# A change to a kernel

A Trainium2 kernel in raw Bass. Each change is traced through the code before it is run; then its result is given, and at the end why.

## The inputs

From the reference program:

~~~python
D_MODEL = 1024
BATCH = 1
SEQ = 1024
DEPTH = 1
DEC_BATCH = 8
DEC_SEQ = 1
PAST_LEN = 2048
PAGE_SIZE = 128
N_HEADS = 8
N_KV_HEADS = 2
GQA = N_HEADS // N_KV_HEADS
HEAD_DIM = 64
NSA_WIDTH = N_HEADS * HEAD_DIM
KV_WIDTH = 2 * N_KV_HEADS * HEAD_DIM
N_GATES = 3 * N_HEADS
CMP_LEN = 32
CMP_STRIDE = 16
CMP_RATIO = CMP_LEN // CMP_STRIDE
SEL_BLOCK = 64
N_SELECT = 16
WINDOW = 512
Q_BLOCK = 128
SSM_WIDTH = D_MODEL - NSA_WIDTH
SSM_GROUP = 16
SSM_GROUPS = SSM_WIDTH // SSM_GROUP
SSM_STATE = 64
MIX_WIDTH = NSA_WIDTH + SSM_WIDTH
IN_WIDTH = NSA_WIDTH + 3 * KV_WIDTH + N_GATES + SSM_WIDTH
D_FF = (D_MODEL * 11 // 4 + 127) // 128 * 128
CONV_W = 3
EPS = 1e-6
NEG = -1e30
BIG = 1e30
kernel_name = 'nsa_s5_hybrid_convffn_step'
~~~

The reference program's inputs, by name, type and shape:

~~~text
x_prompt: float32 [1, 1024, 1024]
x_sample: float32 [8, 1, 1024]
cache_kv_cmp: float32 [1, 160, 128, 2, 2, 64]
cache_kv_sel: float32 [1, 160, 128, 2, 2, 64]
cache_kv_win: float32 [1, 8, 512, 2, 2, 64]
state_ssm_re: float32 [1, 8, 32, 64]
state_ssm_im: float32 [1, 8, 32, 64]
state_ffn_conv: float32 [1, 8, 2, 5632]
page_table: int32 [8, 16]
norm_mix: float32 [1, 1024]
w_in: float32 [1, 1024, 1816]
pe_cmp: float32 [1, 2, 32, 64]
w_cmp: float32 [1, 2, 32, 64, 64]
ssm_a_re: float32 [1, 32, 64]
ssm_a_im: float32 [1, 32, 64]
ssm_log_dt: float32 [1, 32]
ssm_b_re: float32 [1, 32, 64, 16]
ssm_b_im: float32 [1, 32, 64, 16]
ssm_c_re: float32 [1, 32, 16, 64]
ssm_c_im: float32 [1, 32, 16, 64]
ssm_d: float32 [1, 512]
w_glu: float32 [1, 512, 1024]
b_glu: float32 [1, 1024]
w_out: float32 [1, 1024, 1024]
norm_ffn: float32 [1, 1024]
w_up: float32 [1, 1024, 5632]
conv_w: float32 [1, 3, 5632]
conv_b: float32 [1, 5632]
w_down: float32 [1, 2816, 1024]
norm_final: float32 [1024]
~~~

## The kernel

This version passes the check below. Parts that the changes do not touch are left out, as marked.

~~~python
import concourse.bass as bass
from concourse import mybir
F32 = mybir.dt.float32
F32R = mybir.dt.float32r
BF16 = mybir.dt.bfloat16
I32 = mybir.dt.int32
U32 = mybir.dt.uint32
ALU = mybir.AluOpType
ACT = mybir.ActivationFunctionType
AX = mybir.AxisListType
P = 128
D_MODEL = 1024
SEQ = 1024
NB = 8
TOK = SEQ + NB
TG = TOK // 3
KD = D_MODEL // P
NT = SEQ // P
# ... lines 19 to 38 left out
DFF = 2816
NF = DFF // P
# ... lines 41 to 50 left out
def plan(nc, k):
# ... lines 52 to 60 left out
    k.ones, o = at("ones", [P, P], F32, o)
# ... lines 62 to 67 left out
    k.ccol, o = at("ccol", [P, 4, 2 * NF], F32, o)
    k.gates, o = at("gates", [P, NT + 1, NGATE], F32, o)
    k.stat, o = at("stat", [P, 4, NT + 1], F32, o)
# ... lines 71 to 83 left out
def stage_load(nc, k):
# ... lines 85 to 88 left out
    k.crow, o = at("crow", [2 * NF, 4, P], F32, o)
    k.square, o = at("square", [P, 2, D_MODEL], F32, o)
    mean = Mean(nc, "mix")
# ... lines 92 to 99 left out
    with nc.Block() as block:
# ... lines 101 to 107 left out
        def _(pool):
            pool.memset(k.ident[:], 0.0).then_inc(const_made, 1)
            pool.memset(k.ones[:], 1.0)
# ... lines 111 to 124 left out
            pool.affine_select(out=k.seen_cmp[:], in_=k.ones[:, 0:64], compare_op=ALU.is_ge, fill=0.0,
                               base=-31, pattern=[[-SUB, 64]], channel_multiplier=1).then_inc(const_made, 1)
        @block.scalar
        def _(act):
            for n, v in enumerate((k.dram["norm_mix"][0], k.dram["norm_ffn"][0], k.dram["norm_final"], k.dram["b_glu"][0])):
# ... lines 130 to 133 left out
            act.wait_ge(mean.cleared, 1)
            for t in range(NT):
# ... lines 136 to 138 left out
                act.activation(k.square[:, 0], k.xtok[:, t], ACT.Square, scale=D_MODEL ** -0.5, accum_out=k.stat[:, 0, t:t + 1]
                               ).then_inc(mean.summed, 1)
                act.wait_ge(mean.summed, t + 1)
            act.wait_ge(x_loaded[1], 32)
            act.activation(k.square[0:NB, 1], k.xs[:], ACT.Square, scale=D_MODEL ** -0.5, accum_out=k.stat[0:NB, 0, NT:NT + 1]
                           ).then_inc(mean.summed, 1)
            mean.root(k, act)
            act.wait_ge(vt_ready, 1)
            act.activation(k.vcol[:], k.ps[:, 1, 0:32], ACT.Copy)
            act.activation(k.ccol[:], k.ps[:, 1, 32:32 + 8 * NF].rearrange("p (a b) -> p a b", a=4), ACT.Copy)
        @block.tensor
        def _(pe):
# ... lines 151 to 168 left out
            for n in range(4):
                mm = pe.transpose(k.ps[:, 1, 32 + 2 * NF * n:32 + 2 * NF * (n + 1)], k.crow[:, n],
                                  k.ident[0:2 * NF, 0:2 * NF])
            mm.then_inc(vt_ready, 1)
        @block.vector
        def _(dve):
            dve.memset(k.stat[:], 1.0).then_inc(mean.cleared, 1)
# ... lines 176 to 181 left out
            dve.wait_ge(mean.summed, NT + 1)
            mean.invert(k, dve)
class Mean:
    def __init__(self, nc, tag):
        self.cleared = nc.alloc_semaphore(f"cleared_{tag}") if tag == "mix" else None
        self.squared = nc.alloc_semaphore(f"squared_{tag}") if tag != "mix" else None
        self.summed = nc.alloc_semaphore(f"summed_{tag}")
        self.inverted = nc.alloc_semaphore(f"inverted_{tag}")
    def square(self, k, act, sq, d):
        if d >= 2:
            act.wait_ge(self.summed, d - 1)
        act.activation(sq[:, d % 2], k.xT[:, d], ACT.Square, scale=D_MODEL ** -0.5).then_inc(self.squared, 1)
    def sum(self, k, pe, sq, d):
        pe.wait_ge(self.squared, d + 1)
        for t in range(NT + 1):
            n = P if t < NT else NB
            mm = pe.matmul(k.ps[0:n, 3, t * KD + d:t * KD + d + 1], sq[:, d % 2, t * P:t * P + n], k.ones[:, 0:1],
                           start=True, stop=True)
        mm.then_inc(self.summed, 1)
    def gather(self, k, dve):
        dve.wait_ge(self.summed, KD)
        dve.tensor_reduce(k.stat[:, 0, 0:NT], k.ps[:, 3, 0:NT * KD].rearrange("p (t d) -> p t d", d=KD), AX.X, ALU.add)
        dve.tensor_reduce(k.stat[0:NB, 0, NT:NT + 1], k.ps[0:NB, 3, NT * KD:(NT + 1) * KD], AX.X, ALU.add
                          ).then_inc(self.inverted, 1)
        dve.wait_ge(self.inverted, 1)
        self.invert(k, dve, 1)
    def invert(self, k, dve, before=0):
        dve.tensor_scalar(k.stat[:, 1], k.stat[:, 0], EPS, None, ALU.add).then_inc(self.inverted, 1)
        dve.wait_ge(self.inverted, before + 1)
        dve.reciprocal(k.stat[:, 2], k.stat[:, 1]).then_inc(self.inverted, 1)
        self.done = before + 2
    def root(self, k, act, done=2):
        act.wait_ge(self.inverted, done)
        return act.activation(k.stat[:, 3], k.stat[:, 2], ACT.Sqrt)
class PooledMean(Mean):
    def __init__(self, nc, tag):
        super().__init__(nc, tag)
        self.pooled = nc.alloc_semaphore(f"pooled_{tag}")
        self.rooted = nc.alloc_semaphore(f"rooted_{tag}")
    def square(self, k, act, sq, d):
        if d >= 2:
            act.wait_ge(self.pooled, max(1, d - 2))
        act.activation(sq[:, d % 2], k.xT[:, d], ACT.Square, scale=D_MODEL ** -0.5).then_inc(self.squared, 1)
    def pool(self, pool, sq, total, d):
        pool.wait_ge(self.squared, d + 1)
        if d >= 2:
            pool.wait_ge(self.pooled, d - 1)
        pool.tensor_tensor(total[:], sq[:, 0] if d == 1 else total[:], sq[:, d % 2], ALU.add).then_inc(self.pooled, 1)
    def sum(self, k, pe, sq, total, m):
        if m == 0:
            pe.wait_ge(self.pooled, KD - 2)
        else:
            pe.wait_ge(self.squared, KD)
        x = (total[:], sq[:, (KD - 1) % 2])[m]
        for t in range(NT + 1):
            n = P if t < NT else NB
            mm = pe.matmul(k.ps[0:n, 3, 2 * t + m:2 * t + m + 1], x[:, t * P:t * P + n], k.ones[:, 0:1], start=True, stop=True)
        mm.then_inc(self.summed, 1)
    def gather(self, k, dve):
        dve.wait_ge(self.summed, 2)
        dve.tensor_reduce(k.stat[:, 0, 0:NT], k.ps[:, 3, 0:2 * NT].rearrange("p (t d) -> p t d", d=2), AX.X, ALU.add)
        dve.tensor_reduce(k.stat[0:NB, 0, NT:NT + 1], k.ps[0:NB, 3, 2 * NT:2 * NT + 2], AX.X, ALU.add).then_inc(self.inverted, 1)
        dve.wait_ge(self.inverted, 1)
        self.invert(k, dve, 1)
    def root(self, k, act, done=2):
        super().root(k, act, done).then_inc(self.rooted, 1)
class TailMean(Mean):
    POOLED = 5
# ... lines 250 to 255 stand in the diff
            act.wait_ge(self.pooled, max(1, d - self.POOLED))
        act.activation(sq[:, d % self.POOLED], k.xT[:, d], ACT.Square, scale=D_MODEL ** -0.5).then_inc(self.squared, 1)
    def pool(self, pool, sq, total):
        for d in range(1, self.POOLED):
            pool.wait_ge(self.squared, d + 1)
# ... lines 261 to 280 stand in the diff
        super().root(k, act, 3).then_inc(self.rooted, 1)
class Scaling:
    def __init__(self, nc, k, tag, gain, place):
        self.gain, self.k = gain, k
        self.factor, _ = k.at(f"factor_{tag}", [P, TOK], F32, place)
        self.spread = nc.alloc_semaphore(f"spread_{tag}")
        self.kept = nc.alloc_semaphore(f"factor_kept_{tag}")
        self.normed = nc.alloc_semaphore(f"normed_{tag}")
    def multiply(self, pe):
        k = self.k
        for t in range(NT + 1):
            n = P if t < NT else NB
            mm = pe.matmul(k.ps[:, 4 + t // 4, t % 4 * P:t % 4 * P + n], k.stat[0:n, 3, t:t + 1].broadcast_to([n, P]),
                           k.ident[0:n, 0:n], start=True, stop=True)
        mm.then_inc(self.spread, 1)
    def keep(self, act):
        act.wait_ge(self.spread, 1)
        act.activation(self.factor[:], self.k.ps[:, 4:7, :].rearrange("p a n -> p (a n)")[:, 0:TOK], ACT.Copy).then_inc(self.kept, 1)
    def scale(self, dve, a):
        k = self.k
        if a == 0:
            dve.wait_ge(self.kept, 1)
        dve.scalar_tensor_tensor(k.mixT[:, a], k.xT[:, a], k.vcol[:, self.gain + a:self.gain + a + 1], self.factor[:],
                                 ALU.mult, ALU.mult).then_inc(self.normed, 1)
def stage_project(nc, k):
    at = k.at
    hT = k.mixT
    k.w_kvg, o = at("w_kvg", [P, KD, KVG], F32, k.off_tmp)
    k.w_qu, o = at("w_qu", [P, KD, NSAW], F32, o)
    wv = k.dram["w_in"][0].rearrange("(k p) n -> p k n", p=P)
    w_q = nc.alloc_semaphore("w_q")
    w_kv = nc.alloc_semaphore("w_kv")
    projected = nc.alloc_semaphore("projected")
    left_act = nc.alloc_semaphore("left_act")
    left_dve = nc.alloc_semaphore("left_dve")
    rows_out = nc.alloc_semaphore("rows_out")
    cmp_out = nc.alloc_semaphore("cmp_out")
    k.cmp_rows_stored = (cmp_out, 16 * NT)
    k.stores.append(k.cmp_rows_stored)
    n_rows_out = [0]
    NQ = NSAW // P
    BT_FILLS, KK_FILLS = 8, 4
    JOBS = [("q", b) for b in range(NQ)] + [("kv", t) for t in range(NT + 1)] + [("u", t) for t in range(CH + 1)]
    BT_JOBS = {("kv", 2 + x): (2 * x, 2 * x + 1) for x in range(BT_FILLS // 2)}
    KK_JOBS = {("u", x): x for x in range(KK_FILLS)}
    SHORT_JOB, C_JOB = ("q", 1), ("q", 3)
    KVH = KVG // 2
    scaling = Scaling(nc, k, "mix", 0, k.off_u)
    plan_early(nc, k)
    k.x_kept = nc.dram_tensor("x_kept", (P, KD * TOK), F32, kind="Internal").ap()
    k.x_spilled = nc.alloc_semaphore("x_spilled")
    ldt_in = nc.alloc_semaphore("p_in")
# ... lines 333 to 363 left out
    with nc.Block() as block:
        @block.sync
        def _(sp):
# ... lines 367 to 373 left out
            for n, c in enumerate((k.dram["ssm_c_re"], k.dram["ssm_c_im"])):
                sp.dma_start(k.Cin[:, n], c[0].rearrange("g c p -> c g p")).then_inc(c_in, 16)
            for n, b in enumerate((k.dram["ssm_b_re"], k.dram["ssm_b_im"])):
# ... lines 377 to 384 left out
            def rows_to(dst, src, stored=rows_out):
                n_rows_out[0] += 16 * (stored is rows_out)
                sp.dma_start(dst, src).then_inc(stored, 16)
            outs = [k.dram["p_kv_cmp"], k.dram["p_kv_sel"], k.dram["p_kv_win"]]
            for t in range(NT):
# ... lines 390 to 394 left out
                for n, out in enumerate(outs):
# ... lines 396 to 404 left out
            for n, out in enumerate((k.dram["s_kv_cmp"], k.dram["s_kv_sel"], None)):
                dst = k.dram["s_kv_win"][0, :, WIN - 1] if out is None else out[0, :, 0]
# ... lines 407 to 424 left out
        def _(pe):
            scaling.multiply(pe)
            for j, (kind, t) in enumerate(JOBS):
# ... lines 428 to 452 left out
                if (kind, t) == SHORT_JOB:
                    pe.wait_ge(params, 1)
                    for n, q in enumerate(SHORT):
# ... lines 456 to 489 left out
        def leave(eng, copy, half, left, after):
            for j, (kind, t) in enumerate(JOBS):
# ... lines 492 to 522 left out
        def _(act):
            scaling.keep(act)
# ... lines 525 to 527 left out
            act.activation(k.PA[:, MAG], k.PA[:, X], ACT.Exp).then_inc(sined, 1)
# ... lines 529 to 551 left out
        def _(dve):
# ... lines 553 to 568 left out
            def angles():
                dve.wait_ge(sined, 1)
                for dst, a in ((X, ARE), (TH, AIM)):
                    ins = dve.tensor_tensor(t(dst).rearrange("j (g p) -> j g p", g=2), t(a).rearrange("j (g p) -> j g p", g=2),
                                            bc(k.ldt[:], 2, PS), ALU.mult)
                    if dst == X:
# ... lines 575 to 704 left out
DT, X, MAG, TH, COS, SIN, ABR, ABI, FR, FI, DEN, ZR, T0, T1, T2, ARE, AIM = range(17)
# ... lines 706 to 752 left out
def stage_compress(nc, k):
# ... lines 754 to 761 left out
    k.late, o = at("late", [HD, 2, NKV, 2, P], F32, o)
# ... lines 763 to 778 left out
    with nc.Block() as block:
# ... lines 780 to 798 left out
        def _(pe):
            def turn(j, f, n):
# ... lines 801 to 823 left out
            for F in range(FILLS * (NB + 1) + LAG):
                j, f = divmod(F, FILLS)
                if j <= NB:
# ... lines 827 to 833 left out
                    turn(j, f, width.get(j, P))
# ... lines 835 to 860 left out
        def _(act):
# ... lines 862 to 865 left out
            def shift(j, n):
# ... lines 867 to 869 left out
                act.activation(k.late[:, j % 2, :, :, 0:n],
# ... lines 871 to 874 left out
        def _(dve):
# ... lines 876 to 881 left out
            def combine(j, n):
                dve.wait_ge(shifted, j + 1)
                if j == 0:
                    link(dve.tensor_tensor(k.cbias[:], k.ps[0:HD, 4, NSUBP:2 * P:P], k.late[:, 0, 0, :, NSUBP + 1], ALU.add))
                    n = NSUBP
                for c in range(4):
                    x, h = c // 2, c % 2
                    first = k.ps[0:HD, 4 + 2 * (j % 2) + h, x * P:x * P + n - 1]
                    last = k.late[:, j % 2, h, x, 1:n]
# ... lines 891 to 899 left out
def stage_attend(nc, k):
# ... lines 901 to 925 left out
    k.top, o = at("top", [P, 2, BRANCHES, GQA], F32, o)
# ... lines 927 to 984 left out
    added = nc.alloc_semaphore("a_added")
# ... lines 986 to 1001 left out
    k.attend_sems = [v_turned, v_kept, gated, k_turned, k_upper, k_first, k_rest, v_copied, g_copied, k2_rows, k2_const, kc_upper, kc_split, minus_made, masked,
                     v_set, q_rest, q_upper, looked, reduced, scored, powered, valued, kept, turned, weighed, added, grow_in, gates_out,
                     a_link, lanes_made, s_const, *unit_in, s_turned, s_kept, s_scored, s_taken, s_valued, s_topped, s_powered, s_weighed]
    GROUPS = [(i, kvh) for i in range(NT) for kvh in range(NKV)]
    def q_of(g):
        i, kvh = GROUPS[g]
        return k.qT[:, GQA * kvh:GQA * (kvh + 1), i * P:i * P + P]
    def blocks_of(i):
        return [list(range(i + 1)), list(range(max(0, i - WIN // P), i + 1)), [0]]
    def looks_of(i):
        out = []
        for br, bl in enumerate(blocks_of(i)):
            n = GQA if br == CMP else max(1, 4 // len(bl))
            cut = len(bl) if len(bl) <= 4 else (len(bl) + 1) // 2
            for h in range(0, GQA, n):
                out.append((br, h, n, 0, cut))
                if cut < len(bl):
                    out.append((br, h, n, cut, len(bl)))
        return out
    ORDER = [("split", 0), ("split", 1)] + [("look", 0, *s) for s in looks_of(0)] + [("merge", 0), ("turn", 0)]
    for g, (i, kvh) in enumerate(GROUPS):
        nxt = [("look", g + 1, *s) for s in looks_of(GROUPS[g + 1][0])] if g + 1 < len(GROUPS) else []
        sel, win, _ = blocks_of(i)
        n_scores, n_looks, scores, looks = len(sel) + len(win), len(nxt), 0, 0
        for br, bl in ((SEL, sel), (WINDOW, win)):
            for n, b in enumerate(bl):
                ORDER.append(("score", g, br, b))
                scores += 1
                while looks * n_scores < n_looks * scores:
                    ORDER.append(nxt[looks])
                    looks += 1
                if g and br == SEL:
                    if n == 0:
                        ORDER.append(("out", g - 1, SEL))
                    if n == max(0, len(bl) - 2):
                        ORDER.append(("value", g - 1, CMP))
                if g and br == WINDOW:
                    if n == min(1, len(bl) - 1):
                        ORDER.append(("out", g - 1, WINDOW))
            if g and br == SEL:
                ORDER.append(("out", g - 1, CMP))
                ORDER.append(("value", g - 1, WINDOW))
        ORDER.append(("score", g, CMP, 0))
        if g + 1 < len(GROUPS):
            ORDER += [("merge", g + 1), ("turn", g + 1)]
        if g + 2 < len(GROUPS):
            ORDER.append(("split", g + 2))
        ORDER.append(("value", g, SEL))
    END = len(GROUPS) - 1
    ORDER += [("out", END, SEL), ("value", END, CMP), ("out", END, CMP), ("value", END, WINDOW), ("out", END, WINDOW)]
    SCORES = [step[1:] for step in ORDER if step[0] == "score"]
    VALUES = [step[1:] for step in ORDER if step[0] == "value"]
    assert VALUES == [step[1:] for step in ORDER if step[0] == "out"]
    LOOKS = [step for step in ORDER if step[0] in ("look", "merge", "turn")]
# ... lines 1056 to 1069 stand in the diff
                  ("cmp weigh", "cmp heads", "sel weigh", "o keep"), ("cmp max", "sel max")):
        for m, step in enumerate([step for step in SAMPLE if step[0] in kinds]):
            order_of[step] = m
    UNIT_STEPS = [step for step in SAMPLE if step[0] == "key turn" or step[0] == "p value"]
    FEEDS = [(step, step[1:] if step[0] == "key turn" else (step[1], step[2], 2 * step[3] + m)) for step in UNIT_STEPS
             for m in range(1 if step[0] == "key turn" else 2)]
    unit_of = {}
    for u, (step, _) in enumerate(FEEDS):
        unit_of.setdefault(step, []).append(u)
    def cost(step):
        kind, g, *rest = step
        return {"score": 0.45, "look": 0.3, "turn": 0.1, "out": 0.45, "split": 0.0, "merge": 0.0,
                "value": 0.86 * len(blocks_of(GROUPS[g][0])[rest[0]]) if kind == "value" else 0.0}[kind]
    total = sum(cost(step) for step in ORDER)
    whole, done, placed = ORDER, 0.0, 0
    ORDER = []
    for step in whole:
        ORDER.append(step)
        done += cost(step)
        while placed < len(SAMPLE) and placed * total < len(SAMPLE) * (done - 4.0):
            ORDER.append(SAMPLE[placed])
            if SAMPLE[placed] in unit_of:
                ORDER += [("unit", u + UNITS) for u in unit_of[SAMPLE[placed]] if u + UNITS < len(FEEDS)]
            placed += 1
    for step in SAMPLE[placed:]:
        ORDER.append(step)
        ORDER += [("unit", u + UNITS) for u in unit_of.get(step, []) if u + UNITS < len(FEEDS)]
    def scores_to(g, br):
        return max(n for n, s in enumerate(SCORES) if s[:2] == (g, br)) + 1
    def look_bank(n):
        return IN_BANK.index(n) % 2
    def wait_bank(pe, n):
        m = IN_BANK.index(n)
        if m >= 2:
            pe.wait_ge(reduced, IN_BANK[m - 2] + 1)
    TURN, ROW = 2, 3
    CUTS = (0, 2, 1, 3)
    HALF = GROUPS.index((4, 0))
    def key_half(c):
        return slice(4 * P * (c % 2), 4 * P * (c % 2 + 1))
    with nc.Block() as block:
        @block.sync
        def _(sp):
            sp.wait_ge(gated, 2)
            sp.wait_ge(lanes_made, 1)
            sp.dma_start(gates_kept, k.gates[0:NB, NT, :]).then_inc(gates_out, 16)
            sp.wait_ge(gates_out, 16)
            for bb in range(NH2):
                sp.dma_start(k.grow[LANES * bb:LANES * bb + NH], gates_kept.rearrange("(n b) (h z) -> b h n z", b=NH2, z=3)[bb],
                             allow_slow_non_contiguous=True).then_inc(grow_in, 16)
            sp.wait_ge(grow_in, 16 * NH2)
            sp.wait_ge(q_rest, len(GROUPS))
# ... lines 1122 to 1130 left out
        def _(pe):
            for n, c in enumerate(CUTS):
# ... lines 1133 to 1157 left out
            for step in ORDER:
# ... lines 1159 to 1190 left out
                elif kind == "turn":
                    pe.wait_ge(reduced, looks)
                    wait_bank(pe, looks)
                    pe.transpose(k.ps[0:ROWS, look_bank(looks), 0:P], k.top[:, g % 2].rearrange("p b h -> p (b h)"),
                                 k.ident[:]).then_inc(looked, 1)
                    looks += 1
                elif kind == "score":
# ... lines 1198 to 1214 left out
                    if mask is not None:
# ... lines 1216 to 1256 left out
                elif kind == "cmp turn":
                    to_turn(step)
                    pe.wait_ge(s_weighed, order_of["cmp weigh", g] + 1)
# ... lines 1260 to 1262 left out
                elif kind == "importance":
# ... lines 1264 to 1269 left out
                elif kind == "vc turn":
# ... lines 1271 to 1274 left out
                elif kind == "key turn":
# ... lines 1276 to 1281 left out
                elif kind == "key score":
                    f, = rest
                    to_row(step)
                    pe.wait_ge(s_kept, order_of["key turn", g, f, NH2 - 1] + 1)
# ... lines 1286 to 1288 left out
                elif kind == "p turn":
                    f, = rest
                    to_turn(step)
                    pe.wait_ge(s_weighed, order_of["sel weigh", g] + 1)
# ... lines 1293 to 1296 left out
                elif kind == "p value":
# ... lines 1298 to 1300 left out
                    pe.wait_ge(s_kept, order_of["p turn", g, f] + 1)
# ... lines 1302 to 1308 left out
                elif kind == "new turn":
# ... lines 1310 to 1313 left out
                elif kind == "new value":
                    pe.wait_ge(s_kept, order_of["new turn", g] + 1)
# ... lines 1316 to 1321 left out
                elif kind == "o turn":
                    to_turn(step)
                    pe.wait_ge(s_weighed, order_of["o keep", g] + 1)
                    pe.transpose(k.ps[:, TURN, 0:P], k.o_row[:], k.ident[:]).then_inc(s_turned, 1)
        @block.scalar
        def _(act):
# ... lines 1328 to 1356 left out
            for step in ORDER:
# ... lines 1358 to 1361 left out
                elif kind == "cmp exp":
# ... lines 1363 to 1365 left out
                elif kind == "cmp keep":
                    act.wait_ge(s_turned, order_of["cmp turn", g] + 1)
# ... lines 1368 to 1371 left out
                elif kind == "vc keep":
                    act.wait_ge(s_turned, order_of["vc turn", g] + 1)
                    act.activation(k.vcs[0:NCMP].rearrange("p b r -> p (b r)"), k.ps[0:NCMP, TURN, :], ACT.Copy).then_inc(s_kept, 1)
                elif kind == "key keep":
                    f, bb = rest
                    act.wait_ge(s_turned, order_of["key turn", g, f, bb] + 1)
# ... lines 1378 to 1380 left out
                elif kind == "sel exp":
                    act.wait_ge(s_topped, order_of["sel max", g] + 1)
# ... lines 1383 to 1386 left out
                elif kind == "p keep":
                    f, = rest
                    act.wait_ge(s_turned, order_of["p turn", g, f] + 1)
# ... lines 1390 to 1392 left out
                elif kind == "new keep":
                    act.wait_ge(s_turned, order_of["new turn", g] + 1)
                    act.activation(k.dT[:].rearrange("b a r -> b (a r)"), k.ps[0:NB, TURN, 0:2 * P], ACT.Copy).then_inc(s_kept, 1)
                elif kind == "o place":
                    act.wait_ge(s_turned, order_of["o turn", g] + 1)
# ... lines 1398 to 1421 left out
        def _(pool):
# ... lines 1423 to 1477 left out
            def fetch(u):
                (kind, *_), (n, f, bb) = FEEDS[u]
                if u >= UNITS:
                    before = FEEDS[u - UNITS][0]
                    pool.wait_ge(s_turned if before[0] == "key turn" else s_valued, order_of[before] + 1)
# ... lines 1483 to 1499 left out
        def _(dve):
# ... lines 1501 to 1562 left out
            for step in ORDER:
                kind, g, *rest = step
                i, kvh = GROUPS[min(g, len(GROUPS) - 1)]
                if kind == "look":
# ... lines 1567 to 1571 left out
                    to = k.top_hi[:, br, h0:h0 + nh] if b_lo else k.top[:, g % 2, br, h0:h0 + nh]
                    dve.tensor_reduce(to, s, AX.X, ALU.max).then_inc(reduced, 1)
                    looks += 1
                elif kind == "merge":
                    dve.wait_ge(reduced, looks)
                    if i >= 4:
                        dve.tensor_tensor(k.top[:, g % 2, 0:2], k.top[:, g % 2, 0:2], k.top_hi[:], ALU.max).then_inc(reduced, 1)
# ... lines 1579 to 1581 left out
                elif kind == "turn":
# ... lines 1583 to 1593 left out
                elif kind == "out":
# ... lines 1595 to 1598 left out
                    dve.reciprocal(k.norm[:, 0], o[:, :, HD]).then_inc(added, 1)
                    dve.wait_ge(added, steps + 1)
                    z = (1, 2, 0)[br]
                    gate = k.gates[:, i, 3 * GQA * kvh:3 * GQA * (kvh + 1)].rearrange("p (h z) -> p h z", z=3)[:, :, z]
                    dve.tensor_tensor(k.norm[:, 1], k.norm[:, 0], gate, ALU.mult).then_inc(added, 1)
                    dve.wait_ge(added, steps + 2)
# ... lines 1605 to 1608 left out
                    if br == SEL:
                        dve.sem_inc(added, 2)
                    else:
                        dve.tensor_tensor(acc, k.part[:], acc, ALU.add).then_inc(added, 2)
                    dve.wait_ge(added, steps + 4)
                    outs += 1
                elif kind == "cmp max":
# ... lines 1616 to 1619 left out
                    link(dve.tensor_reduce(k.ss[:, 0, 0:1], k.pcs[:, 0, 0:NCMP], AX.X, ALU.max))
                    dve.tensor_scalar(k.ss[:, 0, 1:2], k.ss[:, 0, 0:1], -SCALE, None, ALU.mult).then_inc(s_topped, 1)
                elif kind == "cmp weigh":
# ... lines 1623 to 1628 left out
                elif kind == "cmp heads":
                    dve.wait_ge(s_kept, order_of["cmp turn", g] + 1)
                    link(dve.tensor_reduce(k.heads[0:NCMP], k.pcsT[0:NCMP, 0, :].rearrange("p (a g) -> p a g", g=GQA), AX.X, ALU.add))
                    dve.tensor_copy(k.pcsT[0:NCMP, 2, :].rearrange("p (a g) -> p a g", g=GQA), bc(k.heads[0:NCMP], 2, GQA)
                                    ).then_inc(s_weighed, 1)
                elif kind == "top":
                    dve.wait_ge(s_scored, order_of["importance", g] + 1)
                    dve.tensor_copy(k.imp[:, 0, 0:NSEL], k.ps[:, ROW, 0:NSEL]).then_inc(s_taken, 1)
                    dve.wait_ge(s_taken, order_of["importance", g] + 1)
# ... lines 1638 to 1644 left out
                elif kind == "score keep":
# ... lines 1646 to 1653 left out
                elif kind == "sel max":
                    dve.wait_ge(s_taken, order_of["key score", g, FILLS - 1] + 1)
                    dve.tensor_reduce(k.ss[:, 1, 0:1], k.sbuf[:, 0:PAST + 1], AX.X, ALU.max)
                    link(dve.tensor_reduce(k.ss[:, 2, 0:1], k.wbuf[:, 0:WIN + 1], AX.X, ALU.max))
                    dve.tensor_scalar(k.ss[:, 1:3, 1:2], k.ss[:, 1:3, 0:1], -SCALE, None, ALU.mult).then_inc(s_topped, 1)
                elif kind == "sel weigh":
                    dve.wait_ge(s_powered, order_of["sel max", g] + 1)
# ... lines 1661 to 1665 left out
                elif kind == "o keep":
# ... lines 1667 to 1732 left out
def ssm_programs(nc, k, w_out):
# ... lines 1734 to 1790 left out
    def sync(sp):
        sp.dma_start(k.PB[:].rearrange("p a j -> p (a j)"), k.pb_kept).then_inc(pb_back, 16)
        for n, h in enumerate((k.dram["state_ssm_re"], k.dram["state_ssm_im"])):
# ... lines 1794 to 1804 left out
    def tensor(pe):
# ... lines 1806 to 1850 left out
        for bank in range(4):
# ... lines 1852 to 1858 left out
        for bank in range(4, 7):
# ... lines 1860 to 1883 left out
        for b in range(4):
            pe.wait_ge(wg_rest, b + 1)
            for z in (1, 0):
                if b:
                    pe.wait_ge(sigm if z else glu_out, b)
                for a in range(4):
                    if b == 0 and z == 1:
                        pe.wait_ge(g_split, 2 * (a + 1))
                    for m, (w, x) in enumerate(((k.w_glu_up, k.g_up), (k.w_glu_up, k.g_rest), (k.w_glu_rest, k.g_up))):
# ... lines 1893 to 1921 left out
    def scalar(act):
# ... lines 1923 to 1959 left out
        for n, out in enumerate((k.dram["p_ssm_re"], k.dram["p_ssm_im"])):
            act.dma_start(out[0, 0].rearrange("(j g) p -> j (g p)", g=2), k.ends[0:NJ, 1, n]).then_inc(ssm_out, 16)
        for n, out in enumerate((k.dram["s_ssm_re"], k.dram["s_ssm_im"])):
# ... lines 1963 to 1975 left out
        S = [k.ps[:, 4 * n:4 * n + 4, :].rearrange("p x (a c) -> p (x a) c", c=NCH) for n in range(2)]
# ... lines 1977 to 2048 left out
class WOut:
    def __init__(self, nc, k):
        self.k = k
        self.mean = PooledMean(nc, "ffn")
# ... lines 2053 to 2058 left out
        self.added = nc.alloc_semaphore("o_added")
# ... lines 2060 to 2085 left out
    def tensor(self, pe):
        k = self.k
        for d in range(KD):
            pe.wait_ge(self.w_upper, d + 1)
            pe.wait_ge(self.w_rest, d + 1)
            if d >= 2:
                pe.wait_ge(self.added, d - 1)
# ... lines 2093 to 2096 left out
            for a in range(KD):
                if d == 0:
                    pe.wait_ge(self.m_split, a + 1)
                for m, (wn, x) in enumerate(((0, self.mix_up(a)), (0, k.mix_rest[:, a]), (1, self.mix_up(a)))):
# ... lines 2101 to 2104 left out
        self.mean.sum(k, pe, k.sq_ffn, k.sq_total, 0)
        self.mean.sum(k, pe, k.sq_ffn, k.sq_total, 1)
    def scalar(self, act, first_weights):
# ... lines 2108 to 2110 left out
        for d in range(KD):
            if d + 2 < KD:
                self.round_weights(act, d + 2)
            act.wait_ge(self.added, d + 1)
            self.mean.square(k, act, k.sq_ffn, d)
            if d in (2, 3):
                first_weights(d - 2)
        self.mean.root(k, act, 3)
    def gpsimd(self, pool, first_rest):
        k = self.k
        for d in range(KD):
# ... lines 2122 to 2124 left out
            if d >= 4:
                self.mean.pool(pool, k.sq_ffn, k.sq_total, d - 3)
            if d in (4, 5):
                first_rest(d - 4)
        for d in (5, 6):
            self.mean.pool(pool, k.sq_ffn, k.sq_total, d)
    def vector(self, dve):
# ... lines 2132 to 2135 left out
        for d in range(KD):
            dve.wait_ge(self.product, d + 1)
            x = k.xT[:, d].rearrange("p (c t) -> p c t", c=3)
            dve.tensor_tensor(x, k.ps[:, self.bank(d):self.bank(d) + 3, 0:TG], x, ALU.add).then_inc(self.added, 1)
        self.mean.gather(k, dve)
def plan_ffn(nc, k):
# ... lines 2142 to 2153 left out
    k.histT, o = at("histT", [P, 2 * NF, NB, 2], F32, o)
    k.last, o = at("last", [P, 2 * NF, NB + 2], F32, o)
# ... lines 2156 to 2158 left out
    k.sq_total_final, _ = at("sq_total_final", [P, TOK], F32, o)
    k.sq_final, end = at("sq_final", [P, TailMean.POOLED, TOK], F32, k.off_first)
# ... lines 2161 to 2164 left out
def stage_ffn(nc, k):
# ... lines 2166 to 2175 left out
    down_done = nc.alloc_semaphore("down_done")
    left = nc.alloc_semaphore("u_left")
    begun = nc.alloc_semaphore("u_begun")
    added = nc.alloc_semaphore("d_added")
# ... lines 2180 to 2195 left out
    mean = TailMean(nc, "final")
    gained = nc.alloc_semaphore("y_gained")
    y_turned = nc.alloc_semaphore("y_turned")
# ... lines 2199 to 2205 left out
    NL = 2 * NF // 4
    LAST = NF - 1
    def at_step(f):
        return slice(f, f + 1) if isinstance(f, int) else bass.ds(f, 1)
    def steps(eng, body):
        body(0, True, False)
        with eng.Fori(1, LAST) as f:
            body(f, False, False)
        body(LAST, False, True)
    with nc.Block() as block:
        @block.sync
        def _(sp):
# ... lines 2218 to 2242 left out
            with sp.Fori(2, LAST) as f:
                load(f, False)
            load(LAST, False)
# ... lines 2246 to 2253 left out
        def _(pe):
            def turn_history(z):
                for f in range(z * NF, (z + 1) * NF):
                    mm = pe.transpose(k.ps[:, 7 - 4 * z, f % NF * 16:f % NF * 16 + 16], k.hist_row[:, f * P:f * P + P],
# ... lines 2258 to 2263 left out
            pe.wait_ge(w_out.mean.rooted, 1)
            scaling.multiply(pe)
            turn_history(1)
            def product(bank, w, x, start, stop, freed=None, then=()):
                for m, (wn, xn) in enumerate(((0, 0), (0, 1), (1, 0))):
                    if 0 < m <= len(then):
                        pe.wait_ge(*then[m - 1])
                    for c in range(3):
                        if freed is not None and m == 0 and c != 1:
                            pe.wait_ge(added, freed * 2 - (1 if c == 0 else 0))
                        mm = pe.matmul(k.ps[:, bank + c, 0:TG], w(wn), x(xn)[:, c * TG:c * TG + TG],
                                       start=start and m == 0, stop=stop and m == 2)
                return mm
            def up(f, z, first, freed=None, then={}):
                for a in range(KD):
                    if first and z == 0:
                        pe.wait_ge(h_split, a + 1)
                    mm = product(4 * z, lambda n: k.w_split[:, z, n, a, :], lambda n: (k.h_up, k.h_rest)[n][:, a], a == 0, a == KD - 1,
                                 freed if a == 0 else None, then.get(a, ()))
                mm.then_inc(up_done, 1)
            def down(d, freed=None, then=()):
                bank = (4, 0, 4, 0, 0, 4, 0, 4)[d]
                product(bank, lambda n: k.wd_split[:, n, d, :], lambda n: k.gated[:, n], True, True, freed, then).then_inc(down_done, 1)
            def body(f, first, last):
                if first:
                    pe.wait_ge(w_upper, 1)
                    pe.wait_ge(w_rest, 1)
                    up(f, 0, first)
                    pe.wait_ge(w_upper, 2)
                    pe.wait_ge(w_rest, 2)
                    up(f, 1, first)
                    pe.wait_ge(w_upper, 3)
                    pe.wait_ge(w_rest, 3)
                    pe.wait_ge(left, 1)
                    return
                up(f, 0, first, f * 8 - 1, {KD - 2: ((left, f * 2), (added, f * 16)), KD - 1: ((w_upper, f * 3 + 2), (w_rest, f * 3 + 2))})
                pe.wait_ge(gated_rest, f)
                down(0)
                pe.wait_ge(left, f * 2 + 1)
                down(1)
                down(2, f * 8 + 1)
                down(3, f * 8 + 2, ((w_upper, f * 3 + 1), (w_rest, f * 3 + 1)))
                up(f, 1, first, f * 8 + 3)
                down(4, f * 8 + 4)
                pe.wait_ge(left, f * 2 + 2)
                down(5)
                down(6, f * 8 + 5)
                down(7, f * 8 + 6, () if last else ((w_upper, f * 3 + 3), (w_rest, f * 3 + 3)))
            steps(pe, body)
            pe.wait_ge(noted, 2 * NF)
            for n in range(NL):
                if n >= 2:
                    pe.wait_ge(kept, n + 1)
                for a in range(4):
                    mm = pe.transpose(k.ps[0:NB + 2, 3 + 4 * (n % 2), a * P:a * P + P], k.last[:, 4 * n + a, :], k.ident[:])
                mm.then_inc(turned, 1)
            pe.wait_ge(w_upper, 3 * NF)
            pe.wait_ge(w_rest, 3 * NF)
            pe.wait_ge(gated_rest, NF)
            pe.wait_ge(left, 2 * NF)
            pe.wait_ge(kept, NL + 2)
# ... lines 2325 to 2336 stand in the diff
                        if t == 0:
                            pe.wait_ge(gained, 4 * half + a + 1)
                        mm = pe.transpose(k.ps[0:n, BANKS[step % 7], a * P:a * P + P], k.xT[:, 4 * half + a, t * P:t * P + n],
                                          k.ident[:])
                    mm.then_inc(y_turned, 1)
        @block.scalar
        def _(act):
            act.dma_start(k.dram["s_ffn_conv"][0, :, 0], k.dram["state_ffn_conv"][0, :, 1]).then_inc(hist_out, 16)
            def upper(f, z, loaded):
                act.wait_ge(loaded, f * 16 + 16)
                act.activation(k.w_split[:, z, 0], k.w_raw[:, z], ACT.Copy).then_inc(w_upper, 1)
            ssm_scalar(act)
            w_out.scalar(act, lambda z: upper(0, z, (a_in, g_in)[z]))
            scaling.keep(act)
            for a in range(KD):
                act.wait_ge(scaling.normed, a + 1)
                act.activation(k.h_up[:, a], k.mixT[:, a], ACT.Copy).then_inc(h_upper, 1)
            act.wait_ge(turned, 2)
            for z in range(2):
                act.activation(k.histT[:, z * NF:(z + 1) * NF].rearrange("p f b r -> p (f b r)"), k.ps[:, 7 - 4 * z, 0:NF * 16], ACT.Copy
                               ).then_inc(kept, 1)
            def leave(f, z):
                act.wait_ge(up_done, f * 2 + (z + 1))
                src = k.ps[:, 4 * z:4 * z + 3, 0:TG]
                act.activation(k.hu[:, z, 2:].rearrange("p (c t) -> p c t", c=3), src, ACT.Copy).then_inc(left, 1)
                act.wait_ge(left, f * 2 + (z + 1))
                act.activation(k.cv[:, z], k.hu[:, z, 2:], ACT.Identity, bias=k.ccol[:, 3, at_step(f + z * NF)],
                               scale=k.ccol[:, 2, at_step(f + z * NF)]).then_inc(begun, 1)
            def body(f, first, last):
                if not first:
                    act.wait_ge(gated_rest, f)
                    act.wait_ge(noted, f * 2)
                leave(f, 0)
                if not last:
                    upper(f + 1, 0, a_in)
                leave(f, 1)
                if not last:
                    upper(f + 1, 1, g_in)
                act.wait_ge(convolved, f * 2 + 1)
                act.activation(k.cv[:, 0], k.cv[:, 0], ACT.Silu).then_inc(silued, 1)
                act.wait_ge(multiplied, f + 1)
                act.activation(k.gated[:, 0], k.cv[:, 1], ACT.Copy).then_inc(gated_upper, 1)
                act.wait_ge(d_in, f * 16 + 16)
                if not first:
                    act.wait_ge(down_done, f * 8)
                act.activation(k.wd_split[:, 0], k.wd_raw[:], ACT.Copy).then_inc(w_upper, 1)
            steps(act, body)
            for n in range(NL):
                act.wait_ge(turned, n + 3)
                act.activation(k.last_row[:, 4 * P * n:4 * P * (n + 1)], k.ps[0:NB + 2, 3 + 4 * (n % 2), :], ACT.Copy).then_inc(kept, 1)
            act.wait_ge(kept, NL + 2)
            act.dma_start(k.dram["p_ffn_conv"][0, 0], k.last_row[0:2, :]).then_inc(out, 16)
            act.dma_start(k.dram["s_ffn_conv"][0, :, 1], k.last_row[2:, :]).then_inc(out, 16)
            for d in range(KD):
                act.wait_ge(added, 2 * (8 * NF + d + 1))
                mean.square(k, act, k.sq_final, d)
                act.wait_ge(mean.squared, d + 1)
                act.activation(k.xT[:, d], k.xT[:, d], ACT.Copy, scale=k.vcol[:, 16 + d:17 + d]).then_inc(gained, 1)
            mean.root(k, act)
            act.wait_ge(mean.rooted, 1)
            for t in range(NT + 1):
# ... lines 2398 to 2400 left out
                act.activation(row, k.ps[0:n, BANKS[(2 * t + 1) % 7], :], ACT.Copy, scale=k.stat[0:n, 3, t:t + 1]).then_inc(y_act, 1)
        @block.gpsimd
        def _(pool):
            def rest(z):
                pool.tensor_tensor(k.w_split[:, z, 1], k.w_raw[:, z], k.w_split[:, z, 0].bitcast(F32), ALU.subtract).then_inc(w_rest, 1)
            def note(f, z):
                pool.wait_ge(left, f * 2 + (z + 1))
                pool.tensor_copy(k.last[:, at_step(f + z * NF), :].rearrange("p f t -> p (f t)"),
# ... lines 2409 to 2423 left out
                pool.wait_ge(w_upper, f * 3 + (3 if last else 5))
                pool.tensor_tensor(k.wd_split[:, 1], k.wd_raw[:], k.wd_split[:, 0].bitcast(F32), ALU.subtract).then_inc(w_rest, 1)
            steps(pool, body)
            mean.pool(pool, k.sq_final, k.sq_total_final)
        @block.vector
        def _(dve):
            ssm_vector(dve)
            w_out.vector(dve)
            dve.sem_inc(added, 16)
            dve.memset(k.hu[:, :, 0:2], 0.0).then_inc(own, 1)
            for a in range(KD + 1):
                if a < KD:
                    scaling.scale(dve, a)
                if a:
                    dve.wait_ge(h_upper, a)
                    dve.tensor_tensor(k.h_rest[:, a - 1], k.mixT[:, a - 1], k.h_up[:, a - 1].bitcast(F32), ALU.subtract
                                      ).then_inc(h_split, 1)
            dve.wait_ge(own, 1)
            dve.wait_ge(kept, 2)
            def add(f, d):
                bank = (4, 0, 4, 0, 0, 4, 0, 4)[d]
                dve.wait_ge(down_done, f * 8 + (d - 7))
                x = k.xT[:, d].rearrange("p (c t) -> p c t", c=3)
                for part in (slice(0, 2), slice(2, 3)):
                    dve.tensor_tensor(x[:, part], k.ps[:, bank + part.start:bank + part.stop, 0:TG], x[:, part], ALU.add
                                      ).then_inc(added, 1)
            def convolve(f, z):
                dve.wait_ge(begun, f * 2 + (z + 1))
                w1, w0 = k.ccol[:, 1, at_step(f + z * NF)], k.ccol[:, 0, at_step(f + z * NF)]
                old = k.histT[:, at_step(f + z * NF), :, :].rearrange("p f b r -> p (f b) r")
                for n, (w, done, value) in enumerate(((w1, own, f * 2 + (z + 2)), (w0, convolved, None))):
                    dve.scalar_tensor_tensor(k.cv[:, z, 0:SEQ], k.hu[:, z, 1 - n:SEQ + 1 - n], w, k.cv[:, z, 0:SEQ],
                                             ALU.mult, ALU.add)
                    dve.scalar_tensor_tensor(k.cv[:, z, SEQ:TOK], old[:, :, 1 - n], w, k.cv[:, z, SEQ:TOK],
                                             ALU.mult, ALU.add).then_inc(done, 1)
                    if value is not None:
                        dve.wait_ge(own, value)
            def body(f, first, last):
                if not first:
                    for d in range(4):
                        add(f, d)
                convolve(f, 0)
                if not first:
                    for d in range(4, KD):
                        add(f, d)
                convolve(f, 1)
                dve.wait_ge(silued, f + 1)
                dve.wait_ge(convolved, f * 2 + 2)
                dve.tensor_tensor(k.cv[:, 1], k.cv[:, 0], k.cv[:, 1], ALU.mult).then_inc(multiplied, 1)
                dve.wait_ge(gated_upper, f + 1)
                dve.tensor_tensor(k.gated[:, 1], k.cv[:, 1], k.gated[:, 0].bitcast(F32), ALU.subtract).then_inc(gated_rest, 1)
# ... lines 2475 to 2480 stand in the diff
                n = P if t < NT else NB
                dve.wait_ge(y_turned, 2 * t + 1)
                row = k.y_row[:, t, 0:512] if t < NT else k.ys_row[:, 0:512]
                dve.tensor_scalar(row, k.ps[0:n, BANKS[2 * t % 7], :], k.stat[0:n, 3, t:t + 1], None, ALU.mult).then_inc(y_dve, 1)
def build(nc, k, upto=99):
    k.ps = nc.alloc_psum_tensor("ps", [P, 8, 512], F32)
    plan(nc, k)
    k.stores = []
    steps = [lambda: stage_load(nc, k),
             lambda: stage_project(nc, k),
             lambda: stage_compress(nc, k),
             lambda: stage_attend(nc, k),
             lambda: stage_turn_attention(nc, k),
             lambda: (plan_ffn(nc, k), plan_w_out(nc, k), stage_ffn(nc, k))]
    for n, s in enumerate(steps):
        if n < upto:
            s()
    with nc.Block() as block:
        @block.sync
        def _(sp):
            for stored, count in k.stores:
                sp.wait_ge(stored, count)
INPUTS = ["x_prompt", "x_sample", "cache_kv_cmp", "cache_kv_sel", "cache_kv_win", "state_ssm_re", "state_ssm_im",
          "state_ffn_conv", "page_table", "norm_mix", "w_in", "pe_cmp", "w_cmp", "ssm_a_re", "ssm_a_im", "ssm_log_dt",
          "ssm_b_re", "ssm_b_im", "ssm_c_re", "ssm_c_im", "ssm_d", "w_glu", "b_glu", "w_out", "norm_ffn", "w_up",
          "conv_w", "conv_b", "w_down", "norm_final"]
OUTPUTS = {"y_prompt": (1, SEQ, D_MODEL), "y_sample": (NB, 1, D_MODEL),
           "p_kv_cmp": (1, 1, SEQ, 2, NKV, HD), "p_kv_sel": (1, 1, SEQ, 2, NKV, HD), "p_kv_win": (1, 1, WIN, 2, NKV, HD),
           "p_ssm_re": (1, 1, G, PS), "p_ssm_im": (1, 1, G, PS), "p_ffn_conv": (1, 1, 2, 2 * DFF),
           "s_kv_cmp": (1, NB, 1, 2, NKV, HD), "s_kv_sel": (1, NB, 1, 2, NKV, HD), "s_kv_win": (1, NB, WIN, 2, NKV, HD),
           "s_ssm_re": (1, NB, G, PS), "s_ssm_im": (1, NB, G, PS), "s_ffn_conv": (1, NB, 2, 2 * DFF)}
def kernel(**inputs):
    import numpy as _np
    import concourse.bacc as _bacc
    from concourse import mybir as _mybir
    from concourse.bass_utils import run_bass_kernel_spmd as _run
    nc = _bacc.Bacc("TRN2", target_bir_lowering=False, num_devices=1)
    arrays = {}
    k = Net()
    k.dram = {}
    for name in INPUTS:
        a = _np.ascontiguousarray(inputs[name])
        arrays[f"in_{name}"] = a
        k.dram[name] = nc.dram_tensor(f"in_{name}", a.shape, _mybir.dt.from_np(a.dtype), kind="ExternalInput").ap()
    for name, shape in OUTPUTS.items():
        k.dram[name] = nc.dram_tensor(f"out_{name}", shape, _mybir.dt.float32, kind="ExternalOutput").ap()
    build(nc, k)
    r = _run(nc, [arrays], core_ids=[0])
    return tuple(r.results[0][f"out_{name}"] for name in OUTPUTS)
~~~

## The check

Each version is built for the chip and then run in the instruction-level simulator with its race detector on. The run must end, and the outputs must be finite and agree with the reference within bounds. A version can fail by a data race, a semaphore race, a deadlock, NaN or inf, wrong values, a read of memory that it has not written, or a refusal by the build. The simulator fills memory that was never written with NaN and refuses most reads of bytes that still belong to an earlier tile.

## Change 1, to the kernel above

~~~diff
--- before.py
+++ after.py
@@ -250,6 +250,7 @@
     def __init__(self, nc, tag):
         super().__init__(nc, tag)
         self.pooled = nc.alloc_semaphore(f"pooled_{tag}")
+        self.joined = nc.alloc_semaphore(f"joined_{tag}")
         self.rooted = nc.alloc_semaphore(f"rooted_{tag}")
     def square(self, k, act, sq, d):
         if d >= self.POOLED:
@@ -261,20 +262,27 @@
             if d >= 2:
                 pool.wait_ge(self.pooled, d - 1)
             pool.tensor_tensor(total[:], sq[:, 0] if d == 1 else total[:], sq[:, d], ALU.add).then_inc(self.pooled, 1)
-    def sum(self, k, pe, sq, total, d):
-        if d is None:
-            pe.wait_ge(self.pooled, self.POOLED - 1)
-        else:
-            pe.wait_ge(self.squared, d + 1)
-        x, m = (total[:], 3) if d is None else (sq[:, d % self.POOLED], d - self.POOLED)
+    def join(self, dve, sq, total):
+        late = [sq[:, d % self.POOLED] for d in range(self.POOLED, KD)]
+        for n, x in enumerate((late[1], late[2], total[:])):
+            if n < 2:
+                dve.wait_ge(self.squared, self.POOLED + n + 2)
+            else:
+                dve.wait_ge(self.pooled, self.POOLED - 1)
+            if n:
+                dve.wait_ge(self.joined, n)
+            dve.tensor_tensor(late[0], late[0], x, ALU.add).then_inc(self.joined, 1)
+    def sum(self, k, pe, sq):
+        pe.wait_ge(self.joined, KD - self.POOLED)
+        x = sq[:, 0]
         for t in range(NT + 1):
             n = P if t < NT else NB
-            mm = pe.matmul(k.ps[0:n, 3, 4 * t + m:4 * t + m + 1], x[:, t * P:t * P + n], k.ones[:, 0:1], start=True, stop=True)
+            mm = pe.matmul(k.ps[0:n, 3, t:t + 1], x[:, t * P:t * P + n], k.ones[:, 0:1], start=True, stop=True)
         mm.then_inc(self.summed, 1)
     def gather(self, k, dve):
-        dve.wait_ge(self.summed, 4)
-        dve.tensor_reduce(k.stat[:, 0, 0:NT], k.ps[:, 3, 0:4 * NT].rearrange("p (t d) -> p t d", d=4), AX.X, ALU.add)
-        dve.tensor_reduce(k.stat[0:NB, 0, NT:NT + 1], k.ps[0:NB, 3, 4 * NT:4 * NT + 4], AX.X, ALU.add).then_inc(self.inverted, 1)
+        dve.wait_ge(self.summed, 1)
+        dve.tensor_copy(k.stat[:, 0, 0:NT], k.ps[:, 3, 0:NT])
+        dve.tensor_copy(k.stat[0:NB, 0, NT:NT + 1], k.ps[0:NB, 3, NT:NT + 1]).then_inc(self.inverted, 1)
         dve.wait_ge(self.inverted, 1)
         self.invert(k, dve, 1)
     def root(self, k, act):
@@ -1056,14 +1064,14 @@
     looks_before = {step[1]: n for n, step in enumerate(LOOKS) if step[0] == "turn"}
     IN_BANK = [n for n, step in enumerate(LOOKS) if step[0] != "merge"]
     FIRST = [("cmp score",), ("cmp max",), ("cmp exp",), ("cmp weigh",), ("cmp turn",), ("cmp keep",), ("cmp heads",),
-             ("importance",), ("top",), ("vc turn",), ("vc keep",)]
+             ("importance",), ("top",)]
     KEYS = [step for f in range(FILLS) for step in
             [s for bb in range(NH2) for s in (("key turn", f, bb), ("key keep", f, bb))] + [("key score", f), ("score keep", f)]]
     LAST = [step for f in range(FILLS) for step in
             (("p turn", f), ("p keep", f), ("p value", f, 0), ("p value", f, 1))]
     END_OF = [("new turn",), ("new keep",), ("new value",), ("o keep",), ("o turn",), ("o place",)]
     SAMPLE = [(kind, n, *rest) for n in range(2) for kind, *rest in
-              FIRST + KEYS + [("sel max",), ("sel exp",), ("sel weigh",)] + LAST + END_OF]
+              FIRST + KEYS + [("sel max",), ("vc turn",), ("sel exp",), ("vc keep",), ("sel weigh",)] + LAST + END_OF]
     order_of = {}
     for kinds in (("cmp turn", "vc turn", "key turn", "p turn", "new turn", "o turn"),
                   ("cmp score", "importance", "key score", "new value"), ("p value",),
@@ -2325,12 +2333,12 @@
             for d in range(KD):
                 pe.wait_ge(added, 2 * (8 * NF + (-1 if d == 1 else (0, 0, 1, 2, 4, 3, 5, 6)[d])))
                 down(d)
-            for d in (KD - 3, KD - 2, None, KD - 1):
-                mean.sum(k, pe, k.sq_final, k.sq_total_final, d)
             for t in range(NT + 1):
                 n = P if t < NT else NB
                 for half in range(2):
                     step = 2 * t + half
+                    if step == 7:
+                        mean.sum(k, pe, k.sq_final)
                     if step >= 7:
                         pe.wait_ge((y_dve, y_act)[(step - 7) % 2], (step - 7) // 2 + 1)
                     for a in range(4):
@@ -2475,6 +2483,7 @@
             steps(dve, body)
             for d in range(KD):
                 add(NF, d)
+            mean.join(dve, k.sq_final, k.sq_total_final)
             mean.gather(k, dve)
             dve.wait_ge(mean.rooted, 1)
             for t in range(NT + 1):
~~~

### Trace

1. Hunks in order.
   - `TailMean.__init__` gains semaphore `joined`.
   - The `sum(…, d)` passes become a DVE `join` over `sq` slots 0..2 and `total`, plus one `sum` of `sq[:, 0]` into PSUM bank 3, columns 0..8. `gather` waits for `summed` 1 and copies those columns to `k.stat`.
   - In `SAMPLE`, `vc turn` and `vc keep` leave `FIRST` and sit around `sel exp`. They touch PSUM bank `TURN` (2), `k.vcs`, `s_turned` and `s_kept`.
   - On PE the four sums before the output transposes become one sum at `step == 7`.
   - On DVE, `mean.join` goes between the last `add` and `mean.gather`.

2. Slots of `sq_final`, with POOLED = 5 and KD = 8. Squares d = 0..4 fill slots 0..4. Square 5 takes slot 0, 6 takes slot 1 and 7 takes slot 2. The waits `max(1, d - self.POOLED)` give `pooled` 1, 1 and 2. The Pool step d=1 reads slots 0 and 1 and raises `pooled` to 1. Step d=2 reads slot 2 and raises it to 2. So each reused slot has been read before its new square. `pooled` ends at 4, with `total` = squares 0..4.

3. `join` by hand, with `late` = slots 0, 1, 2 holding squares 5, 6, 7.
   - n=0 waits for `squared` ≥ 5+0+2 = 7, so square 6 and, on the strict FIFO ScalarE queue, square 5 are done. It writes slot 0 = 5+6, and `joined` becomes 1.
   - n=1 waits for `squared` ≥ 8 and `joined` ≥ 1, adds square 7, and `joined` becomes 2.
   - n=2 waits for `pooled` ≥ 4 and `joined` ≥ 2, adds `total`, and `joined` becomes 3.
   
   The Trainium skill's vector engine page warns that DRAIN does not make a same-engine read-after-write safe. The chain through slot 0 has a semaphore wait at each link. All eight squares enter exactly once.

4. Does the DVE write into slot 0 meet an older reader? The other reader is Pool step d=1. Square 5 waited for `pooled` ≥ 1 before it overwrote the slot, and `join` waits for later squares, so the order carries over. No ScalarE write to slots 0..2 follows square 7. Operands are fp32 SBUF tensors of [128, TOK], starting at partition 0, with output equal to the first input. That is legal for `tensor_tensor`.

5. `sum`: PE waits for `joined` ≥ KD − POOLED = 3, which is the last DVE increment. For t=0..7 n is 128, and for t=8 n is 8. The stationary slice is [128, n], the moving operand is `k.ones[:, 0:1]`, and the output is `k.ps[0:n, 3, t:t+1]`. The last slice is 1024..1032, exactly TOK = 1032. `start=True` clears written bits over the bank, but each column is a single matmul and the clear leaves data alone. So columns 0..8 survive.

6. `gather`: `summed` is incremented once, on the last matmul, and matmuls complete in program order. The copies read columns 0..7 on 128 rows and column 8 on rows 0..7, all written. The second copy raises `inverted` to 1, `invert` brings it to 3, and `root` waits for 3. The first copy has no increment of its own. The later reader, `tensor_scalar` on `k.stat[:, 0]`, waits for the second copy's completion, which follows the first on the FIFO engine. The scale `D_MODEL ** -0.5` squared makes the column a mean, and `join` has already added all eight squares into slot 0, so replacing a reduction by a copy keeps the value. Rows 8..127 of column NT are initialised from the load stage's memset.

7. Does the moved sum deadlock? PE runs steps 0..6 first. Steps 0 and 1 wait for `gained` 1..4 and 5..8. ScalarE raises those after squares that need only `added` and `pooled`, and neither needs the final sum. Step 7 calls `mean.sum` before `pe.wait_ge((y_dve, y_act)[0], 1)`. DVE needs `rooted` for that first row, `rooted` needs `inverted` 3, and that needs `summed` 1, which PE has by then issued. DVE does `join` after its last `add`, and PE has issued every `down` before the transposes. No cycle closes.

8. Does bank 3 collide with neighbours? Before the transposes PE waits for `kept` ≥ NL+2, so ScalarE's reads of the `last` transposes in banks 3 and 7 are over. The `down` products use banks 0..2 and 4..6. The definition of `BANKS` is left out. Steps 0..6 take seven distinct entries if it has seven banks. In the passing version the transposes followed the sums with no wait for `gather`, so bank 3 in the list would already have overwritten the sums. That points to a list without bank 3, though the line is unseen. The PE's `t`, `n` and `mm` inside `sum` are locals of that method, so the outer loop keeps its own.

9. Could `y_row` share bytes with `sq_final`? Its placement is not printed. DVE writes rows after `rooted`, and ScalarE after the same wait. `rooted` follows the single sum that reads slot 0 and the join that reads `total`, so even shared bytes would be ordered.

10. The `SAMPLE` change. `order_of` is rebuilt by filtering `SAMPLE`, so turn indices renumber together. With old numbering `vc turn` was index 1 after `cmp turn`. Now the first key turn is 1 and `vc turn` follows all key turns. On PE the turn order is cmp, keys, vc, p, new, o. On ScalarE the keeps run cmp, keys, vc, p, new, then `o place`. The two orders match, so `s_turned` and `s_kept` counts stay aligned. `fetch` waits with `order_of[before] + 1`, which is also recomputed.

11. Is there a cycle around `sel exp`? ScalarE runs `sel exp` (waiting for `s_topped` from `sel max`), then `vc keep` (waiting for `vc turn`). PE issues `vc turn` after the last key score. `sel max` needs `score keep` of the last fill, which needs that key score, already issued. `p turn` waits for `sel weigh`, which needs `sel exp` but no later ScalarE step. There is no circle.

12. Who reads `k.vcs`, and is it before the keep? The reader is in left-out lines. The printed `key score`, `p value` and `new value` wait on key, p and new turns. `cmp heads` and `importance` concern `pcsT`, and a weighted value sum fits `new value`, whose `new turn` wait covers the keep. For n=1 the keep comes after the n=0 value steps on PE, because `vc turn` is issued behind them and matmuls complete in order. The body of `vc turn`, its bank wait and its source's lifetime are also unseen.

13. Weighing. No printed line yields a fault. The riskiest new access is PE's read of slot 0 after three in-place DVE additions, closed by `pe.wait_ge(self.joined, KD - self.POOLED)`. The residual doubt is the unseen consumer and source of `k.vcs`. The forecast is a pass.

Verdict before the run: it passes the check (chance of passing: 87 in 100).

### Result

The version failed with a data race.

~~~text
PsumBankConflict: PSUM bank conflict (core 0): DVE READ(ps) and the earlier PE WRITE(ps) both use PSUM bank 0, partitions 0-31, and nothing orders them: the earlier instruction is PE instruction #9182 and engine DVE is only synchronized with PE instructions through #9169.
Prior Instruction I-10668 :  PE Matmult wait:S[y_gained]>=4 out=[dt.float32@ps_set+384:[[4096, 128], [1, 128]]] in=[dt.float32@ident_49_set:[[128, 128], [1, 128]], dt.float32@xT_61_set+3096:[[8256, 128], [1, 128]]] start_tensor_calc=True stop_tensor_calc=True is_transpose=True tile_size=(128, 128) tile_position=(0, 0)  update:S[y_turned]++1
Current Instruction I-11594 : DVE TensorTensor wait:S[down_done]>=175 out=[dt.float32@xT_61_set+6192:[[8256, 128], [1, 688]]] in=[dt.float32@ps_set:[[4096, 128], [512, 2], [1, 344]], dt.float32@xT_61_set+6192:[[8256, 128], [1, 688]]] op=AluOpType.add  update:S[d_added]++1
~~~

## Trying a fix

The message sets DVE's `add(NF, 6)` (its wait is `down_done` >= 176 + 6 - 7 = 175, reading banks 0 and 1) against PE #9182, the `a == 3` transpose of step 0 into bank 0. From #9169, `down(7)` takes nine matmuls and the transposes start at #9179. Before #9182 PE has waited only for `added` 2 * (176 + 6) = 364, through add 5, and `gained` 4, which implies 360. The deleted sum of `KD - 1` waited for `squared` 8, hence for all adds; moving the sum to step 7 lost that order. A repair must order the first seven transposes after adds 6 and 7, whose operands fill banks 0 to 2 and 4 to 6. As the `BANKS` line is left out, one wait for 368 before the loop covers both.

~~~diff
--- before.py
+++ after.py
@@ -2334,4 +2334,5 @@
                 pe.wait_ge(added, 2 * (8 * NF + (-1 if d == 1 else (0, 0, 1, 2, 4, 3, 5, 6)[d])))
                 down(d)
+            pe.wait_ge(added, 2 * (8 * NF + KD))
             for t in range(NT + 1):
                 n = P if t < NT else NB
~~~

The final count of `added` is 16 + 21 * 16 + 8 * 2 = 368, exactly the new wait, so it can be met and follows every DVE read of the product banks. The adds need only `down` products that PE has issued already, so no cycle arises, and the single sum stays at step 7. The remaining risk is a fault hidden behind this one, such as wrong values from the moved `vc turn` or a clash over `y_row`; it looks small. Chance of passing: 91 in 100.

The patched version passed the check.

The run confirms that waiting for `added` 368 before the output transposes closes the race, and that nothing hidden behind it fails the check; the patched version was not run on a chip. The patch cures the fault. The sentence before the run that a repair must order the first seven transposes claimed too much: only steps 0 and 1 lacked order, because step 1 ends with a wait for `gained` 8, which implies `added` 368 for every later step on PE. The patch orders a little more than bank 0 needs: step 0 could start at `added` 365, so its overlap with add 7 is given up. The sum stays at `step == 7`. The `SAMPLE` move was not tested alone.

## Why change 1 failed

The rule comes from the message and the Trainium skill's PSUM page: accesses by two engines must be ordered by bank and quadrant. Before the change that order came through ScalarE, whose last square follows the last add. A chip could be harmed too: that page gives `PSUM_COLLISION` and wrong reads, and an early transpose could overwrite the product before the add (not run).

The trace in hindsight. Step 8 went wrong. It said "The `down` products use banks 0..2 and 4..6" and tested only ScalarE's reads and bank 3, not whether DVE had finished reading the last products. Step 7 examined the move for deadlock and noted that step 0 waits for `gained` 1 to 4, without turning that into `added` 360, or setting PE's own wait of 364 against the 365 to which the first part of add 6, the last reader of bank 0, raises `added`. Step 13 was false as well: it said "No printed line yields a fault" and named PE's read of slot 0 as the riskiest access.

The printed lines were enough to show a fault, given step 8's own inference of seven distinct banks without bank 3. Steps 0 and 1 then take two different banks, of which at most one is bank 7, so at least one is a bank that add 6 or add 7 reads, and at the first transpose of either step PE is ordered only after add 5. Add 7, in banks 4 to 6, was not covered before the last transpose of step 1, which waits for `gained` 8. The message gives bank 0 for step 0; the banks of the other steps are not printed.

Step 12's guess that the value sum fits `new value` stays unproved, though the patched version passed with the moved `vc keep`.

To carry over. When a block whose waits also shielded later writes is moved behind them, compute what the remaining waits guarantee at the first write into each PSUM bank, and compare it with the last access to that bank on every other engine.
